# A change to a kernel

A Trainium2 kernel in raw Bass. Each change is traced through the code before it is run; then its result is given, and at the end why.

## The inputs

From the reference program:

~~~python
D_MODEL = 1024
BATCH = 1
SEQ = 256
DEPTH = 1
A_HEADS = 8
A_HEAD_DIM = 64
A_WIDTH = A_HEADS * A_HEAD_DIM
MOBA_BLOCK = 256
MOBA_TOPK = 3
MOBA_Q_CHUNK = 32
REL_BUCKETS = 32
REL_MAX_DIST = 128
B_HEADS = 8
B_HEAD_DIM = 64
B_WIDTH = B_HEADS * B_HEAD_DIM
DECAY_LORA = 64
AAA_LORA = 64
GATE_LORA = 160
GN_EPS = 64e-5
COL_A = 3 * A_WIDTH
COL_B = 3 * B_WIDTH + DECAY_LORA + AAA_LORA + GATE_LORA
COL_G = 2 * D_MODEL
TOTAL_IN = COL_A + COL_B + COL_G
PEER_HEADS = 8
PEER_NKEYS = 128
PEER_EXPERTS = PEER_NKEYS * PEER_NKEYS
PEER_TOPK = 16
PEER_QDIM = 256
PEER_HALF = PEER_QDIM // 2
PEER_CHUNK = 128
RMS_EPS = 1e-6
NEG = -1e30
kernel_name = 'moba_rwkv7_peer_hybrid'
_drawn_inputs = setup_inputs
def setup_inputs(seed: int = 0) -> dict:
    key = jax.random.key(seed)
    ks = jax.random.split(key, 26)
    f32 = jnp.float32
    L = DEPTH
    def nrm(k, shape, scale):
        return jax.random.normal(k, shape, f32) * scale
    ratio = jnp.arange(B_WIDTH, dtype=f32) / (B_WIDTH - 1)
    return {
        'x': nrm(ks[0], (BATCH, SEQ, D_MODEL), 1.0),
        'norm1_g': 1.0 + nrm(ks[1], (L, D_MODEL), 0.02),
        'w_in': nrm(ks[2], (L, D_MODEL, TOTAL_IN), D_MODEL ** -0.5),
        'rwkv_mu': jax.random.uniform(ks[3], (L, COL_B), f32),
        'w0': (-6.5 + 5.0 * ratio ** 0.85)[None, :] + nrm(ks[4], (L, B_WIDTH), 0.1),
        'w_lora_up': nrm(ks[5], (L, DECAY_LORA, B_WIDTH), 0.1),
        'a0': nrm(ks[6], (L, B_WIDTH), 0.1),
        'a_lora_up': nrm(ks[7], (L, AAA_LORA, B_WIDTH), AAA_LORA ** -0.5),
        'g_lora_up': nrm(ks[8], (L, GATE_LORA, B_WIDTH), GATE_LORA ** -0.5),
        'k_k': 0.85 + nrm(ks[9], (L, B_WIDTH), 0.05),
        'k_a': 1.0 + nrm(ks[10], (L, B_WIDTH), 0.05),
        'r_k': nrm(ks[11], (L, B_HEADS, B_HEAD_DIM), 0.1),
        'lnx_g': 1.0 + nrm(ks[12], (L, B_WIDTH), 0.02),
        'lnx_b': nrm(ks[13], (L, B_WIDTH), 0.02),
        'w_proj_a': nrm(ks[14], (L, A_WIDTH, D_MODEL), A_WIDTH ** -0.5),
        'w_proj_b': nrm(ks[15], (L, B_WIDTH, D_MODEL), B_WIDTH ** -0.5),
        'w_out': nrm(ks[16], (L, D_MODEL, D_MODEL), D_MODEL ** -0.5),
        'norm2_g': 1.0 + nrm(ks[17], (L, D_MODEL), 0.02),
        'peer_wq': nrm(ks[18], (L, D_MODEL, PEER_HEADS * PEER_QDIM), D_MODEL ** -0.5),
        'peer_subkeys': nrm(ks[19], (L, PEER_HEADS, 2, PEER_NKEYS, PEER_HALF), PEER_HALF ** -0.5),
        'peer_u': nrm(ks[20], (L, PEER_EXPERTS, D_MODEL), D_MODEL ** -0.5),
        'peer_v': nrm(ks[21], (L, PEER_EXPERTS, D_MODEL), 0.5),
        'rel_bias': nrm(ks[22], (A_HEADS, REL_BUCKETS), 0.5),
        'normf_g': 1.0 + nrm(ks[23], (D_MODEL,), 0.02),
    }
def setup_inputs(seed=0):
    import zlib
    import numpy as np
    out = dict(_drawn_inputs(seed))
    spreads = {}
    factors = {'lnx_g': 2.976, 'lnx_b': 2.873, 'normf_g': 2.902}
    for name, (base, spread) in spreads.items():
        noise = np.random.default_rng([zlib.crc32(name.encode()), seed]).standard_normal(out[name].shape)
        drawn = base * np.exp(spread * noise) if base else spread * noise
        out[name] = jnp.asarray(drawn.astype(out[name].dtype))
    for name, factor in factors.items():
        out[name] = (out[name] * factor).astype(out[name].dtype)
    return out
~~~

## The kernel

This version passes the check below. Parts that the changes do not touch are left out, as marked.

~~~python
import math
from contextlib import ExitStack
import concourse.bass as bass
from concourse import mybir
F32 = mybir.dt.float32
F32R = mybir.dt.float32r
F16 = mybir.dt.float16
U32 = mybir.dt.uint32
ALU = mybir.AluOpType
ACT = mybir.ActivationFunctionType
AX_X = mybir.AxisListType.X
P = 128
T = 256
# ... lines 14 to 18 left out
W = HEADS * HD
CT = W // P
# ... lines 21 to 25 left out
GATE_AT = [10, 12, 14] + list(range(30, 43))
U_QKV = 18
# ... lines 28 to 34 stand in the diff
LO_QUERY = 3
RMS_EPS = 1e-6
# ... lines 37 to 63 left out
def block_program(nc, x_t, w_in, w_proj, w_out, w_q, u_t, u_rows, v_t, vecs, gain_row, lora_wa, lora_g, rel_bias_t, bucket_onehot,
                  consts, subkeys_t, out):
    with ExitStack() as ctx:
        def sb(name, shape, dt=F32):
            return ctx.enter_context(nc.sbuf_tensor(name, shape, dt))
        def sem(name):
            return ctx.enter_context(nc.semaphore(name))
        arena_at = -(-nc.sbuf_base // 32) * 32
        arena = sb("arena", [P, P * T])
        xT = sb("xT", [P, KT, T])
        xb_at = -(-nc.sbuf_base // 32) * 32
        xb = sb("xb", [P, KT, 2, T], F32R)
        xh, xl = xb[:, :, 0, :], xb[:, :, 1, :]
# ... lines 77 to 114 left out
        PS = ctx.enter_context(nc.psum_tensor("PS", [P, 8, 512], F32))
# ... lines 116 to 119 left out
        blk = con[:, C_BLK:C_BLK + P]
# ... lines 121 to 138 left out
        def gate(m):
            if m < 4:
                return early_gates[:, m, :]
            if m < 7:
                return con[:, (C_M4 + T, C_M4 + 2 * T, C_NM1)[m - 4]:][:, 0:T]
            return area(3072 + T * (m - 7), T) if m < 10 else late_gates[:, m - 10, :]
        ob = nc.alloc_sbuf_tensor_at("ob", [P, 2, KT, T], F32R, offset=arena_at + 4 * 4096)
        oh, ol = ob[:, 0], ob[:, 1]
        R0 = 8192
# ... lines 148 to 160 left out
        mixw, mixg = area(R0 + 21504, 256, 1, T), area(R0 + 21760, 512, 2, T)
        kB, vB, rB = area(R0 + 16384, 1024, CT, T), area(R0 + 17408, 1024, CT, T), area(R0 + 18432, 1024, CT, T)
        mix = [mixw[:, 0, :]] + [kB[:, c, :] for c in range(CT)] + [mixg[:, c, :] for c in range(2)]
        mix += [rB[:, c, :] for c in range(CT)] + [vB[:, c, :] for c in range(CT)]
        rowsb = area(R0 + 1024, 512)
        relb = area(R0 + 1536, 8)
        lwa = area(R0 + 22528, 512)
        lg0 = area(R0 + 23040, 512)
        lg1 = area(R0 + 23552, 512)
        bonehot = area(R0 + 24064, 512)
        def slot(n):
            return area(R0 + 1024 * n, 1024, CT, T)
        gB, bonus, bh, kh, vtok = slot(0), slot(1), slot(4), slot(5), area(R0 + 6144, 1024, NT, W)
        KR = area(R0 + 2048, 2048, CT, 2, T)
        tokk = area(R0 + 7168, 512)
        tokb = area(R0 + 7680, 512)
        lw, aB = slot(8), slot(9)
        Lz = area(R0 + 10240, CT * 257, CT, 257)
        scan_ones, mids = PS[:, 3, T:2 * T], PS[:, 3, 0:20].rearrange("p (c n) -> p c n", n=5)
        fall_0 = area(R0 + 11524, 8, CT, NT)
        kk, k2 = area(R0 + 13324, 1024, CT, T), area(R0 + 14348, 1024, CT, T)
# ... lines 182 to 187 stand in the diff
        VT = [area(R0 + 19456, 512, 8, HD), area(R0 + 20480, 512, 8, HD)]
        P1, VA = area(R0 + 21504, 512, 8, HD), area(R0 + 22016, 512, 8, HD)
        Gs = area(R0 + 22528, 512)
        nSK = area(R0 + 23040, 1024, 2, 512)
# ... lines 192 to 197 stand in the diff
        row_tokens = area(P * TD + 3 * D + 2 * P, KT * TG, KT, TG)
        repeated = [xrep[:], area(P * TD + 4 * D, D)]
# ... lines 200 to 202 left out
        S = area(22528, 4096, 2, 16, P)
# ... lines 204 to 238 left out
        hi_made = sem("hi_made")
        lo_dve = sem("lo_made_by_vector")
        lo_pool = sem("lo_made_by_gpsimd")
# ... lines 242 to 252 stand in the diff
        xh_made, xl_dve, xl_pool = sem("xh_made"), sem("xl_made_by_vector"), sem("xl_made_by_gpsimd")
        inv_made, root_made = sem("inverse_made"), sem("root_made")
        kk_root, gn_root, kk_ps, kk_made = sem("kk_root"), sem("gn_root"), sem("kk_sums"), sem("kk_made")
        keep_made, mix_half, gates_bulk = sem("keep_made"), sem("mix_half"), sem("gates_bulk")
        eps_made, osq_made, on_made, oh_made = (sem("eps_made"), sem("o_squared"),
# ... lines 258 to 267 left out
        rkv_made, bon_ps, tok_ps, tok_sb = sem("rkv_made"), sem("bonus_ps"), sem("tok_ps"), sem("tok_sb")
# ... lines 269 to 273 left out
        kept = sem("unchanged_columns_kept")
        p1_act = sem("p1_copied_by_scalar")
# ... lines 276 to 281 stand in the diff
        qh_made, ql_made, h_kept, sums_made = (sem("query_high_made"), sem("query_low_made"), sem("h_kept"),
                                               sem("square_sums_made"))
# ... lines 284 to 291 left out
        halves_in, right_u, halves_u = (sem("halves_of_in_units_summed"),
# ... lines 293 to 308 left out
        def unit_bank(g):
            if g in MIX_AT:
                return MIX_AT.index(g) % 3
            return g % 2 if g >= U_QKV else 3
        def copied(g):
            return 2 + g + 1 - len([u for u in MIX_AT + list(range(26, 30)) if u <= g])
# ... lines 315 to 331 left out
        def _(sp):
            def load(src, j):
                sp.dma_start(raw[:, j, :], src).then_inc(landed[j], 16)
            for q in (0, 2, 3):
                sp.dma_start(xT[:, 2 * q:2 * q + 2, :], x_t[:, 2 * q:2 * q + 2, :]).then_inc(x_in[q], 16)
# ... lines 337 to 344 left out
            for g in range(RAW, U_PROJ):
                sp.wait_ge(unit_done, g - 3)
# ... lines 347 to 357 left out
            for g in range(U_PROJ, U_OUT):
                sp.wait_ge(unit_done, g - 3)
                load(w_proj[g - U_PROJ], g % 4)
            for g in range(U_OUT, U_Q):
                sp.wait_ge(unit_done, g - 3)
                load(w_out[g - U_OUT], g % 4)
            for g in range(U_Q, U_U):
                sp.wait_ge(unit_done, g - 3)
# ... lines 366 to 369 left out
            def load_expert(i, j):
                sp.wait_ge(unit_done, 4 * i + (U_U + j - 3))
# ... lines 372 to 401 left out
            for j in range(RAW):
                sp.wait_ge(unit_done, U_V + j - 3)
# ... lines 404 to 408 left out
            with sp.Fori(1, NKEYS // 8) as i:
                for j in range(2 * RAW):
                    sp.wait_ge(unit_done, 8 * i + (U_V + j - 7))
# ... lines 412 to 417 left out
        def _(pe):
# ... lines 419 to 423 left out
            def splits_ready(g, lo_sem, lo_count):
                pe.wait_ge(hi_made, g + 1)
                pe.wait_ge(lo_sem, lo_count)
            def product(ps, s, mh, ml, k0=0, k1=KT, tile_ready=None):
                for k in range(k0, k1):
                    if tile_ready:
                        tile_ready(k)
                    c = slice(P * k, P * k + P)
                    mm(ps, hi[:, s, c], mh[:, k, :], start=(k == k0), stop=False)
                    mm(ps, hi[:, s, c], ml[:, k, :], start=False, stop=False)
                    last = mm(ps, lo[:, s, c], mh[:, k, :], start=False, stop=(k == k1 - 1))
                return last
            def wide_product(bank, s, both, low_ready, tile_ready=None):
                for k in range(KT):
                    if tile_ready:
                        tile_ready(k)
                    mm(PS[:, bank, :], hi[:, s, P * k:P * k + P], both[:, k].rearrange("p s t -> p (s t)"), start=(k == 0),
                       stop=False, skip_group_check=True)
                pe.wait_ge(lo_pool, low_ready)
                for k in range(KT):
                    last = mm(PS[:, bank, 0:T], lo[:, s, P * k:P * k + P], both[:, k, 0, :], start=False, stop=(k == KT - 1),
                              skip_group_check=True)
                return last
# ... lines 447 to 461 left out
            pe.sem_inc(act_evac, 2)
            pe.sem_inc(hot_ps, 2)
            pe.wait_ge(ones_made, 2)
            for _ in range(16):
                mm(PS[:, 3, 0:224], warm[:, 0:P], warm[:, 0:224], start=True, stop=True)
            for q in range(4):
                pe.wait_ge(sq_dve, q + 1)
                for k in (2 * q, 2 * q + 1):
                    last = mm(PS[:, 7, 0:T], ones, sq[:, k, :], start=(k == 0), stop=(k == KT - 1))
            last.then_inc(ss_ps, 1)
            def low_last(g):
                pe.wait_ge(hi_made, g + 1)
# ... lines 474 to 482 left out
                else:
                    pe.wait_ge(lo_pool, g + 1 - LO_FIRST)
                for k in range(KT):
                    last = mm(PS[:, g, 0:T], lo[:, g, P * k:P * k + P], uh[:, k, :], start=False, stop=(k == KT - 1))
                last.then_inc(unit_done, 1)
# ... lines 488 to 490 left out
            def low_weights_last(g, mh, ml, tile_ready=None):
# ... lines 492 to 498 left out
                pe.wait_ge(lo_pool, g + 1 - LO_FIRST)
# ... lines 500 to 502 left out
            def in_unit(g, tile_ready=None):
                pe.wait_ge(hi_made, g + 1)
                before = [p for p in range(g) if unit_bank(p) == unit_bank(g) and p not in range(26, 30)]
                if before and before[-1] in WIDE:
                    pe.wait_ge(halves_in, WIDE.index(before[-1]) + 1)
                elif before and before[-1] in MIX_AT:
                    pe.wait_ge(mix_made, MIX_AT.index(before[-1]) + 1)
                elif before:
                    pe.wait_ge(act_evac, copied(before[-1]))
                if g == GATE_AT[0]:
                    pe.wait_ge(mid_made, 1)
                if g in WIDE:
                    wide_product(unit_bank(g), g % 4, xb, g + 1 - LO_FIRST).then_inc(unit_done, 1)
                elif g < PLAIN_UNITS:
                    low_weights_last(g, uh, ul).then_inc(unit_done, 1)
                else:
                    low_weights_last(g, xh, xl, tile_ready).then_inc(unit_done, 1)
# ... lines 520 to 529 left out
            for c in range(CT):
                col, o = slice(P * c, P * c + P), slice(T * (c % 2), T * (c % 2) + T)
                b = 3 + 2 * (c // 2)
                mm(PS[:, b, o], lwa[0:LORA, col], mixw[0:LORA, 0, :], start=True, stop=True)
                last = mm(PS[:, b + 1, o], lwa[LORA:P, col], mixw[LORA:P, 0, :], start=True, stop=True)
                if c % 2:
# ... lines 536 to 541 stand in the diff
                              stop=True)
                    if c % 2:
                        last.then_inc(done, 1)
# ... lines 545 to 548 left out
            head_sums(KK_BANKS, tmp, kk_ps)
# ... lines 550 to 556 left out
                if c % 2:
                    last.then_inc(g_lor_ps, 1)
# ... lines 559 to 567 stand in the diff
                for c in range(CT):
                    o, tokens = PS[:, bank, P * c:P * c + P], src[:, c, P * n:P * n + P]
# ... lines 570 to 572 left out
            for k in range(0, 16, 2):
# ... lines 574 to 583 left out
                if k % 4 == 2:
                    units(U_QKV + CT + k // 4)
            pe.wait_ge(tok_sb, 4)
            def value_unit(g):
                splits_ready(g, lo_pool, g + 1 - LO_FIRST)
                for k in (2 * (g - 26), 2 * (g - 26) + 1):
                    c = slice(W * (k % 2), W * (k % 2) + W)
                    for n in range(NT):
                        o, t = PS[:, 2 + n, :], slice(P * n, P * n + P)
                        mm(o, xh[:, k, t], hi[:, g % 4, c], start=(k == 0), stop=False)
                        mm(o, xl[:, k, t], hi[:, g % 4, c], start=False, stop=False)
                        last = mm(o, xh[:, k, t], lo[:, g % 4, c], start=False, stop=(k == KT - 1))
                last.then_inc(unit_done, 1)
# ... lines 597 to 603 stand in the diff
                if h == 3:
                    pe.wait_ge(xt_dve, 1)
# ... lines 606 to 612 left out
            def level_blocks(s):
                for m in (2 * (s % 4), 2 * (s % 4) + 1):
                    for d in range(2):
                        yield m, half_rows(d), 1 - d if s >= STEPS - 4 else d
# ... lines 617 to 679 left out
            for n in range(NT):
# ... lines 681 to 690 left out
                for c in range(CT):
                    for h in range(2):
                        right = slice(W // 2 * h + HD * c, W // 2 * h + HD * c + HD)
                        mm(PS[half_rows(h), 4, right], WT[half_rows(h), 4 * n + c, :], Gs[half_rows(h), right], start=True, stop=True)
                for c in range(CT):
                    for h in range(2):
                        right = slice(W // 2 * h + HD * c, W // 2 * h + HD * c + HD)
# ... lines 698 to 735 left out
            for h in range(HEADS):
                b, c = HD * (h % 2), h // 2
                o = PS[b:b + HD, 2 + c // 2, T * (c % 2):T * (c % 2) + T]
                mm(o, vtokA[:, 0, HD * h:HD * h + HD], PT01[:, h, :], start=True, stop=False)
# ... lines 740 to 747 stand in the diff
            pe.wait_ge(ob_made, 2)
            for g in range(U_PROJ, U_OUT):
# ... lines 750 to 769 stand in the diff
                late = 1 if first and j == 0 else 0
                for k in range(KT - late):
                    if tile_ready:
                        tile_ready(k)
                    mm(both_out, hi[:, w, P * k:P * k + P], ob[:, :, k, :], start=(k == 0), stop=False, skip_group_check=True)
                if first and j == 0:
                    pe.wait_ge(lo_dve, LO_FIRST + 1)
                elif first:
                    pe.wait_ge(lo_pool, U_Q - LO_FIRST + j)
                else:
                    pe.wait_ge(lo_dve, 4 * i + (U_Q + j + 1 + LO_DVE_Q))
                for k in range(KT):
                    if late and k == KT - 1:
                        tile_ready(k)
# ... lines 784 to 786 left out
                last.then_inc(unit_done, 1)
            pe.wait_ge(act_evac, ACT_IN + 2)
# ... lines 789 to 819 left out
            def expert_unit(i, j, tile_ready=None):
                pe.wait_ge(hi_made, 4 * i + (U_U + j + 1))
# ... lines 822 to 827 left out
                pe.wait_ge(lo_pool, 4 * i + (LO_POOL_IN + j + 1))
# ... lines 829 to 831 left out
                last.then_inc(unit_done, 1)
# ... lines 833 to 857 left out
            with pe.Fori(1, PICKS_AT + 1) as i:
                for j in range(4):
                    pe.wait_ge(act_evac, 4 * i + (evacs + 2 + j - 3))
# ... lines 861 to 866 left out
            with pe.Fori(PICKS_AT + 1, FIRST // 4) as i:
                for j in range(4):
                    pe.wait_ge(act_evac, 4 * i + (evacs + 2 + j - 3))
                    expert_unit(i, j)
            pe.wait_ge(picks_sb, 3)
            for j in range(4):
                pe.wait_ge(act_evac, evacs + 2 + FIRST + j - 3)
# ... lines 874 to 893 left out
            def value_ready(i, j):
                pe.wait_ge(hi_made, 8 * i + (U_V + j + 1))
# ... lines 896 to 957 left out
        def _(act):
            def make_hi(G, j):
                act.wait_ge(landed[j], 16 * G + 16)
                nc.scalar.copy(hi[:, j, :], raw[:, j, :]).then_inc(hi_made, 1)
# ... lines 962 to 966 left out
            def operand_high(n, k0=0, k1=KT):
                for k in range(k0, k1):
                    act.wait_ge(scaled, KT * n + (k if n else k | 1) + 1)
                    tokens = slice(0, TD) if n else slice(0, T)
                    nc.scalar.copy(joined[:, k, tokens], normed(n, k)[:, tokens]).then_inc(xh_made, 1)
            nc.scalar.dma_start(vec[:, 0:NVEC], vecs).then_inc(vec_in, 16)
            nc.scalar.dma_start(xT[:, 2:4, :], x_t[:, 2:4, :]).then_inc(x_in[1], 16)
            nc.scalar.preload_act_table(ACT.Sqrt)
            act.wait_ge(vec_in, 16)
# ... lines 976 to 981 left out
            act.wait_ge(ss_ps, 1)
# ... lines 983 to 987 left out
            nc.scalar.copy(PS[:, 7, 0:T], x_rms).then_inc(x_inv_made, 1)
            def finished(g):
# ... lines 990 to 994 left out
                else:
                    act.wait_ge(unit_done, g + 1)
# ... lines 997 to 1001 left out
            def evac(*gs):
                for g in gs:
                    c = (g - U_QKV) % CT
                    if g < U_QKV + CT:
                        nc.scalar.copy(query_reversed(qA[:, c, :]), finished(g).rearrange("p (n t) -> p n t", t=P)
                                       ).then_inc(act_evac, 1)
                    else:
                        nc.scalar.copy(kA[:, c, :], finished(g)).then_inc(act_evac, 1)
            def gate_evac(*gs):
                for g in gs:
                    nc.scalar.activation(gate(GATE_AT.index(g)), finished(g), ACT.Sigmoid).then_inc(act_evac, 1)
            def gate_copy(*gs):
                for g in gs:
                    nc.scalar.copy(gate(GATE_AT.index(g)), finished(g)).then_inc(act_evac, 1)
# ... lines 1016 to 1026 left out
            nc.scalar.copy(rowsb[0:HEADS, :], PS[0:HEADS, 3, :]).then_inc(rows_sb, 1)
# ... lines 1028 to 1050 left out
            for b in range(2):
                act.wait_ge(g_lor_ps, b + 1)
                nc.scalar.copy(gB[:, 2 * b:2 * b + 2, :].rearrange("p a b -> p (a b)"), PS[:, 4 + b, :]).then_inc(lor_g, 1)
# ... lines 1054 to 1080 left out
            gate_copy(14)
            falling(2, 3)
# ... lines 1083 to 1088 stand in the diff
                nc.scalar.copy(dst, PS[:, (6, 7, 2, 3)[n], :]).then_inc(tok_sb, 1)
            evac(*range(22, 26))
            act.wait_ge(mat_sb, 16)
            nc.scalar.copy(PS[:, 5, 0:4 * HD], con[:, C_NM1:C_NM1 + 4 * HD]).then_inc(masks_ps, 1)
            for g in range(26, 31):
                hi_ahead(g, 0, 0)
            act.wait_ge(unit_done, 30)
            for n in range(NT):
                nc.scalar.copy(vtokA[:, n, :], PS[:, 2 + n, :]).then_inc(vA_sb, 1)
# ... lines 1098 to 1102 left out
            def first_copied(s):
                act.wait_ge(p1_ps, s + 1)
                nc.scalar.copy(P1[:, pairs(s % 4), :], level_bank(s % 4)).then_inc(p1_act, 1)
            for h in range(4):
                exponential(h, 0)
            for s in range(STEPS):
                act.wait_ge(flip_ps, s + 1)
                nc.scalar.copy(W8[:, pairs(s % 4), :], level_bank(s % 4)).then_inc(flip_sb, 1)
                if s > STEPS - 8:
                    first_copied(s - 1)
                elif 1 <= s < 5:
# ... lines 1114 to 1125 left out
            def p_columns(*heads):
                for h in heads:
                    act.wait_ge(pt_ps, h + 1)
                    nc.scalar.copy(PT01[:, h, :], PS[:, 6 + h % 2, 0:T]).then_inc(pt_sb, 1)
                    nc.scalar.copy(PT2[:, h, :], PS[:, 6 + h % 2, T:T + P]).then_inc(pt_sb, 1)
# ... lines 1131 to 1143 left out
            act.wait_ge(act_evac, copied(30))
            nc.scalar.activation(early_gates[:], early_gates[:], ACT.Sigmoid).then_inc(gates_bulk, 1)
            act.wait_ge(o_ps, 1)
# ... lines 1147 to 1152 stand in the diff
            for b in range(2):
                act.wait_ge(var_ps, b + 1)
# ... lines 1155 to 1157 left out
            def output_high(b):
                act.wait_ge(on_made, b + 1)
                nc.scalar.copy(oh[:, 4 + 2 * b:6 + 2 * b, :].rearrange("p a b -> p (a b)"), PS[:, 6 + b, :]
                               ).then_inc(oh_made, 1)
            gate_copy(37, 38, 39)
            output_high(0)
# ... lines 1164 to 1170 stand in the diff
                if k + 1 < KT:
                    hi_ahead(g + 1, 0, 0)
                act.wait_ge(ysum_made, k + 1)
                nc.scalar.copy(xh[:, k, :], PS[:, PROJ_BANKS[k % 4], 0:T]).then_inc(yh_made, 1)
            for g in range(U_OUT, U_Q):
                k = g - U_OUT
                hi_ahead(g, 0, 0)
                h = PS[:, OUT_BANKS[k % 4], 0:T]
                act.wait_ge(h_made, k + 1)
                nc.scalar.activation(oh[:, k, :], h, ACT.Copy, scale=vec[:, V_N2 + k:V_N2 + k + 1]).then_inc(qh_made, 1)
                nc.scalar.copy(xT[:, k, :], h).then_inc(h_kept, 1)
            def query_evac(i, j, cast=True):
                if cast:
                    hi_ahead(U_Q, i, j)
                act.wait_ge(unit_done, 4 * i + (U_Q + j + 1))
                nc.scalar.copy(qT[:, 4 * i + j, :], PS[:, j, T:2 * T]).then_inc(act_evac, 1)
# ... lines 1187 to 1196 left out
            nc.scalar.copy(row_tokens, xn[:, :, TD:T]).then_inc(row_tokens_made, 1)
# ... lines 1198 to 1207 left out
            def right_copy(i, j):
                act.wait_ge(unit_done, 4 * i + (U_U + j + 1))
                nc.scalar.copy(coef[:, 4 * i + j, :], PS[:, U_BANKS[j], TD:2 * TD]).then_inc(right_u, 1)
            def first_half_gelu(i, j):
                act.wait_ge(halves_u, 4 * i + (j + 1))
                nc.scalar.activation(area(0, P * TD)[:, bass.ds(4 * TD * i + TD * j, TD)], PS[:, U_BANKS[j % 4], 0:TD],
                                     ACT.Gelu).then_inc(act_evac, 1)
# ... lines 1215 to 1256 left out
            def value_hi(i, j):
                arrival, before = value_landing(j % 8)
                act.wait_ge(arrival, 16 * (i + j // 8) + 16 * before + 16)
                nc.scalar.copy(hi[:, (U_V + j) % 4, :], value_raw(j % 8)).then_inc(hi_made, 1)
            def second_right_copy(i, j, last=False):
# ... lines 1262 to 1265 left out
                act.wait_ge(unit_done, 4 * i + (U_U + FIRST + j + 1))
                nc.scalar.copy(right2[:, j % 2, :], PS[:, U_BANKS[j], TD:2 * TD]).then_inc(right_u, 1)
            def second_half_gelu(i, j):
                act.wait_ge(halves_u, 4 * i + (FIRST + j + 1))
                h = PS[:, U_BANKS[j % 4], 0:TD]
                nc.scalar.activation(h, h, ACT.Gelu).then_inc(act_evac, 1)
# ... lines 1272 to 1284 left out
            for n in range(4 * final - 8, 4 * final):
# ... lines 1286 to 1289 left out
                if n == SECOND:
                    act.wait_ge(gates_used, SECOND + 2)
                    for u in range(2):
                        nc.scalar.copy(coef_slot(u)[:, 0:TD], coef[:, u, :]).then_inc(gh_made, 1)
            early_dots, late_dots = COLUMNS[1], COLUMNS[0]
            def make_gh(i, j):
                act.wait_ge(unit_done, 4 * i + (U_V + j - 3))
                nc.scalar.copy(coef_slot(4 + j)[:, 0:TD], coef[:, 4 * i + j, :]).then_inc(gh_made, 1)
# ... lines 1298 to 1350 left out
        def _(pool):
            def make_lo(base, i, j):
                pool.wait_ge(hi_made, 4 * i + (base + j + 1))
                w = (base + j) % 4
                nc.gpsimd.tensor_tensor(lo[:, w, :], raw[:, w, :], hi[:, w, :].bitcast(F32),
                                        ALU.subtract).then_inc(lo_pool, 1)
            def operand_low():
                for k in range(XL_POOL):
                    pool.wait_ge(xh_made, KT + k + 1)
                    nc.gpsimd.tensor_tensor(joined[:, k, TD:2 * TD], xn[:, k, 0:TD], joined[:, k, 0:TD].bitcast(F32),
                                            ALU.subtract).then_inc(xl_pool, 1)
# ... lines 1362 to 1411 left out
        def _(dve):
            steps = [0]
            def link(ins):
                steps[0] += 1
                ins.then_inc(dve_step, 1)
                dve.wait_ge(dve_step, steps[0])
            V = nc.vector
            def make_lo(base, i, j):
                w = (base + j) % 4
                dve.wait_ge(hi_made, 4 * i + (base + j + 1))
                V.tensor_tensor(lo[:, w, :], raw[:, w, :], hi[:, w, :].bitcast(F32),
                                ALU.subtract).then_inc(lo_dve, 1)
            def per_channel(a):
                return vec[:, a:a + 1]
            def rms_inverse(dst, src, inv):
                link(V.tensor_scalar(dst, src, 1.0 / D, RMS_EPS, ALU.mult, ALU.add))
                V.reciprocal(dst, dst).then_inc(inv, 1)
            def rms_scale(n, gain, bank, k0=0, k1=KT):
                if n:
                    dve.wait_ge(rms_ps, 1)
                for k in range(k0, k1):
                    V.scalar_tensor_tensor(out=normed(n, k), in0=xT[:, k, :], scalar=per_channel(gain + k),
                                           in1=PS[:, bank, 0:T], op0=ALU.mult, op1=ALU.mult).then_inc(scaled, 1)
            def operand_low(n, k0, k1):
                for k in range(k0, k1):
                    dve.wait_ge(xh_made, KT * n + (k if n else k | 1) + 1)
                    cols = TD if n else T
                    V.tensor_tensor(joined[:, k, cols:2 * cols], normed(n, k)[:, 0:cols], joined[:, k, 0:cols].bitcast(F32),
                                    ALU.subtract).then_inc(xl_dve, 1)
            V.memset(warm[:].bitcast(F32), 1.0).then_inc(ones_made, 1)
            V.memset(ones, 1.0).then_inc(ones_made, 1)
            V.memset(lg1, 0.0).then_inc(dve_step, 1)
            V.memset(relb[0:64, :], NEG).then_inc(dve_step, 1)
            steps[0] += 2
            V.memset(gn_eps, GN_EPS).then_inc(eps_made, 1)
# ... lines 1447 to 1453 stand in the diff
                        v, right = kA[:, g - U_QKV - CT, :], PS[:, unit_bank(g), T:2 * T]
                    dve.wait_ge(act_evac, copied(g))
                    V.tensor_tensor(v, right, v, ALU.add).then_inc(halves_in, 1)
            def expert_halves(i, j):
                dve.wait_ge(right_u, 4 * i + (j + 1))
                left = PS[:, U_BANKS[j], 0:TD]
                V.tensor_tensor(left, left, coef[:, 4 * i + j, :], ALU.add).then_inc(halves_u, 1)
# ... lines 1461 to 1467 left out
            def square_x(q):
                dve.wait_ge(x_in[q], 16)
                x2 = xT[:, 2 * q:2 * q + 2, :]
                V.tensor_tensor(sq[:, 2 * q:2 * q + 2, :], x2, x2, ALU.mult).then_inc(sq_dve, 1)
            def split_low(*ks):
                for k in ks:
                    dve.wait_ge(uh_made, k + 1)
                    V.scalar_tensor_tensor(out=ul[:, k, :], in0=xT[:, k, :], scalar=per_channel(V_N1 + k),
                                           in1=uh[:, k, :].bitcast(F32), op0=ALU.mult, op1=ALU.subtract).then_inc(ul_made, 1)
# ... lines 1477 to 1485 left out
            dve.wait_ge(vec_in, 16)
            V.tensor_scalar(vec[:, V_KEEP:V_KEEP + NMIX], vec[:, V_MU:V_MU + NMIX], -1.0, 1.0, ALU.mult,
                            ALU.add).then_inc(keep_made, 1)
            def rescale(g):
                dve.wait_ge(unit_done, g + 1)
                V.tensor_tensor(PS[:, unit_bank(g), 0:T], PS[:, unit_bank(g), 0:T], x_rms, ALU.mult).then_inc(unit_scaled, 1)
            def mix_in(*gs):
                for g in gs:
# ... lines 1494 to 1496 left out
                    V.scalar_tensor_tensor(out=mix[g][:, 1:T], in0=PS[:, unit_bank(MIX_AT[g]), 0:T - 1], scalar=per_channel(V_MU + g),
                                           in1=mix[g][:, 1:T], op0=ALU.mult, op1=ALU.add).then_inc(mix_made, 1)
# ... lines 1499 to 1555 left out
            link(V.scalar_tensor_tensor(out=k2, in0=k2, scalar=1.0, in1=kB, op0=ALU.add, op1=ALU.mult))
# ... lines 1557 to 1559 left out
            for c in range(CT):
                last = V.scalar_tensor_tensor(out=rk[:, c, :], in0=rB[:, c, :], scalar=per_channel(V_RK + c),
                                              in1=k2[:, c, :], op0=ALU.mult, op1=ALU.mult)
            last.then_inc(rkv_made, 1)
# ... lines 1564 to 1571 left out
            V.tensor_tensor(turn(KR[:, :, 0, :])[..., 1:P], fall[..., 0:P - 1], turn(kk)[..., 1:P], ALU.mult)
            V.tensor_tensor(KR[:, :, 0, 0:T:P], kk[:, :, 0:T:P], fall_0, ALU.mult)
# ... lines 1574 to 1579 stand in the diff
            dve.wait_ge(mix_made, NMIX)
            for b in range(2):
# ... lines 1582 to 1585 left out
            dve.wait_ge(rkv_made, 2)
# ... lines 1587 to 1589 left out
            for k in range(16):
# ... lines 1591 to 1594 left out
                if k % 4 == 3:
                    unit_halves(U_QKV + CT + k // 4)
# ... lines 1597 to 1601 left out
            for d in range(2):
                last = V.tensor_tensor(S8[half_rows(d)].rearrange("p (n c) t -> p n c t", n=2),
                                       triangle(0)[half_rows(d), :, :, half_rows(d)],
                                       triangle(1)[half_rows(d), :, :, half_rows(d)], ALU.add)
# ... lines 1606 to 1612 left out
            for h in range(HEADS):
                dve.wait_ge(sc_ps, h + 1)
                V.scalar_tensor_tensor(out=Sb[:, h, :], in0=PS[:, S_BANKS[h % 4], 0:384], scalar=HD ** -0.5,
                                       in1=Sb[:, h, :], op0=ALU.mult, op1=ALU.add).then_inc(sc_sb, 1)
# ... lines 1617 to 1650 left out
            for n in range(NT):
                dve.wait_ge(g_ps, n + 1)
                V.tensor_copy(Gs.rearrange("p (a b) -> p a b", a=2), PS[:, 2:4, 0:T]).then_inc(g_sb, 1)
                if n:
                    for c in range(CT):
                        V.scalar_tensor_tensor(out=bonus[:, c, :], in0=bonus[:, c, :], scalar=per_channel(V_LB + c),
                                               in1=gB[:, c, :], op0=ALU.add, op1=ALU.mult)
# ... lines 1658 to 1673 left out
            for b in range(2):
                dve.wait_ge(osq_made, b + 1)
# ... lines 1676 to 1681 stand in the diff
                link(V.tensor_copy(heads[0], o))
                V.tensor_tensor(heads[1], o, heads[0].bitcast(F32), ALU.subtract).then_inc(oa_made, 1)
# ... lines 1684 to 1690 stand in the diff
            for b in range(2):
                V.tensor_tensor(half_bank(b), half_bank(b), bonus[:, 2 * b:2 * b + 2, :], ALU.add).then_inc(on_made, 1)
            for b in range(2):
# ... lines 1694 to 1699 stand in the diff
                                ALU.subtract).then_inc(y_made, 1)
            dve.wait_ge(act_evac, 2 + ACT_IN)
            dve.wait_ge(gates_bulk, 2)
            for k in range(KT):
                pa, pb = PS[:, PROJ_BANKS[k % 4], 0:T], PS[:, PROJ_BANKS[k % 4], T:2 * T]
                dve.wait_ge(unit_done, U_PROJ + k + 1)
                yb = xn[:, k % 2, :]
                V.tensor_tensor(pa, pa, gate(k), ALU.mult)
                link(V.tensor_tensor(yb, pb, gate(KT + k), ALU.mult))
                V.tensor_tensor(pa, pa, yb, ALU.add).then_inc(ysum_made, 1)
# ... lines 1710 to 1712 left out
            def query_low(k):
                dve.wait_ge(qh_made, k + 1)
                dve.wait_ge(h_kept, k + 1)
                V.scalar_tensor_tensor(out=ol[:, k, :], in0=PS[:, OUT_BANKS[k % 4], 0:T], scalar=per_channel(V_N2 + k),
                                       in1=oh[:, k, :].bitcast(F32), op0=ALU.mult, op1=ALU.subtract).then_inc(ql_made, 1)
            def square(k):
                h = PS[:, OUT_BANKS[k % 4], 0:T]
                dve.wait_ge(h_kept, k + 1)
                V.tensor_tensor(sq[:, k, :], h, xT[:, k, :], ALU.mult).then_inc(sq_made, 1)
# ... lines 1722 to 1727 stand in the diff
                    query_low(k - 1)
                if k == 6:
# ... lines 1730 to 1732 left out
            def query_halves(i, j):
                dve.wait_ge(act_evac, 4 * i + (2 + ACT_IN + j + 1))
                q = qT[:, 4 * i + j, :]
                V.tensor_tensor(q, PS[:, j % 4, 0:T], q, ALU.add).then_inc(halves_q, 1)
            dve.wait_ge(sq_made, KT)
            V.tensor_reduce(gt[:], sq.rearrange("p k t -> p t k"), AX_X, ALU.add).then_inc(sums_made, 1)
# ... lines 1739 to 1761 left out
            for n in range(NT):
# ... lines 1763 to 1835 left out
                V.tensor_tensor(b3, b3, best_ps.unsqueeze(2).to_broadcast([P, HEADS, TOPK]),
                                ALU.subtract).then_inc(shift_made, 1)
# ... lines 1838 to 1845 left out
            V.scalar_tensor_tensor(out=staged[tail_tokens, 0, :].bitcast(U32), in0=i2s[tail_tokens, 1, :], scalar=float(NKEYS),
                                   in1=i1s[tail_tokens, 1, :], op0=ALU.mult, op1=ALU.add).then_inc(staged_made, 1)
            dve.wait_ge(picks_made, 1)
            V.tensor_copy(staged[tail_tokens, 1, :], bvs[tail_tokens, 1, :]).then_inc(staged_made, 1)
            for taker, n in zip(takers, GROUPS):
                V.tensor_reduce(taker, ident.rearrange("p (q t) -> p t q", t=n), AX_X, ALU.add).then_inc(taker_made, 1)
# ... lines 1852 to 2021 left out
OUT_BANKS = [2, 3, 4, 5]
# ... lines 2023 to 2027 left out
def shape_constants(np):
# ... lines 2029 to 2040 left out
    low, even = lower_left(1), (r // 2 % 2 == 0)[None, :]
# ... lines 2042 to 2119 left out
~~~

## The check

Each version is built for the chip and then run in the instruction-level simulator with its race detector on. The run must end, and the outputs must be finite and agree with the reference within bounds. A version can fail by a data race, a semaphore race, a deadlock, NaN or inf, wrong values, a read of memory that it has not written, or a refusal by the build. The simulator fills memory that was never written with NaN and refuses most reads of bytes that still belong to an earlier tile. The race detector takes semaphore waits and drains, with what follows from them, as order. Queue order serves between TensorE's matmuls and transposes, except in the row-tile case below; on another engine it does not order a compute instruction's write after an earlier compute instruction's read, whatever the distance. It also counts as data races, when nothing orders them, two engines on one PSUM bank and 32-partition quadrant, reads included; two matmuls from different row tiles of one tiling mode into one bank and quadrant; and two Pool instructions in which different Q7 cores both read or both write the same 16 partitions, the cores being counted from each operand's start partition. A wait on an engine's compute instruction covers its earlier compute instructions. Most reads of SBUF or PSUM bytes last written under another tensor's name are refused, padding included.

## Change 1, to the kernel above

~~~diff
--- before.py
+++ after.py
@@ -28,7 +28,7 @@
 ACT_IN = 2 * CT + NB_GATE
 U_PROJ = NMIX + ACT_IN + CT
 LO_FIRST = 1
-WIDE = list(range(18, 26))
+WIDE = list(range(18, 26)) + list(range(37, 43))
 PLAIN_UNITS = 6
 NKEYS = 128
 TOPK = 16
@@ -182,6 +182,9 @@
         grow = PS[:, 4:6, :].rearrange("p b (c t) -> p (b c) t", c=2)
         fall = PS[:, 6:8, :].rearrange("p b (c n t) -> p (b c) n t", c=2, n=2)
         tmp, rk = area(R0 + 19456, 1024, CT, T), area(R0 + 20480, 1024, CT, T)
+        blk_bonus = nc.alloc_sbuf_tensor_at("blk_bonus", [P, P], F32R, offset=arena_at + 4 * (R0 + 22528))
+        rk_high = nc.alloc_sbuf_tensor_at("rk_high", [P, CT, T], F32R, offset=arena_at + 4 * (R0 + 8192))
+        rk_low = nc.alloc_sbuf_tensor_at("rk_low", [P, CT, T], F32R, offset=arena_at + 4 * (R0 + 20480))
         mats = area(R0 + 8192, 8192, 16, 4, P)
         S32 = area(R0 + 16896, 512, 8, HD)
         S8, W8, WT = area(R0 + 16384, 512, 8, HD), area(R0 + 17408, 512, 8, HD), area(R0 + 18432, 512, 8, HD)
@@ -192,6 +195,9 @@
         ST = area(R0 + 24064, 512, 2, CT, HD)
         turned = area(R0 + 4096, 512, CT, P)
         rstd, osq = area(R0 + 17408, 1024, CT, T), area(R0 + 18432, 1024, CT, T)
+        blk_var = nc.alloc_sbuf_tensor_at("blk_var", [P, P], F32R, offset=arena_at + 4 * (R0 + 21504))
+        osq_high = nc.alloc_sbuf_tensor_at("osq_high", [P, CT, T], F32R, offset=arena_at + 4 * (R0 + 19456))
+        osq_low = nc.alloc_sbuf_tensor_at("osq_low", [P, CT, T], F32R, offset=arena_at + 4 * (R0 + 20480))
         coef = area(0, P * TD, P, TD)
         rows_at = [area(P * TD + D * n, D) for n in ROW_BLOCKS]
         staged = area(P * TD + 3 * D, 2 * P, 2, P)
@@ -242,11 +248,10 @@
         unit_done = sem("unit_multiplied")
         act_evac = sem("act_evacuated")
         dve_step = sem("dve_step")
-        act_step = sem("act_step")
         const_in, mask_in = sem("const_in"), sem("mask_in")
         x_in = [sem(f"x_in{q}") for q in range(4)]
-        vec_in, ones_made, sq_act, sq_dve, ss_ps = (sem("vec_in"), sem("ones_made"), sem("x_squared_by_scalar"),
-                                                    sem("x_squared_by_vector"), sem("x_square_sums"))
+        vec_in, ones_made, sq_dve, ss_ps = (sem("vec_in"), sem("ones_made"), sem("x_squared_by_vector"),
+                                            sem("x_square_sums"))
         uh_made, ul_made, x_root, unit_scaled = sem("uh_made"), sem("ul_made"), sem("x_root"), sem("unit_scaled")
         x_inv_made, x_rms_made = sem("x_inverse_made"), sem("x_rms_kept")
         sq_made, ss_made, rms_ps, scaled = sem("sq_made"), sem("ss_made"), sem("rms_spread"), sem("scaled")
@@ -276,6 +281,7 @@
         p1_ps, p1_sb, x_ps, x_sb = sem("p1_ps"), sem("p1_sb"), sem("x_ps"), sem("x_sb")
         g_ps, g_sb, sk_ps, sk_sb, st_ps, st_sb = (sem("g_ps"), sem("g_sb"), sem("sk_ps"), sem("sk_sb"), sem("st_ps"),
                                                   sem("st_sb"))
+        head_high, head_low = sem("head_terms_high_made"), sem("head_terms_low_made")
         o_ps, var_ps, ob_made = sem("o_ps"), sem("var_ps"), sem("ob_made")
         y_made, h_made = sem("y_made"), sem("h_made")
         ysum_made, yh_made = sem("gated_sum_made"), sem("y_high_made")
@@ -536,6 +542,12 @@
                     last.then_inc(lor_ps, 1)
             units(5)
             in_unit(6, low_part_made(0))
+            def head_sums_of_parts(banks, ones_at, high, low):
+                for c in range(CT):
+                    o = PS[:, banks[c // 2], T * (c % 2):T * (c % 2) + T]
+                    mm(o, ones_at[:], high[:, c, :], start=True, stop=False)
+                    last = mm(o, ones_at[:], low[:, c, :], start=False, stop=True)
+                    yield c, last
             def head_sums(banks, src, done):
                 for c in range(CT):
                     last = mm(PS[:, banks[c // 2], T * (c % 2):T * (c % 2) + T], blk, src[:, c, :], start=True,
@@ -559,9 +571,10 @@
             units(*range(9, U_QKV + CT))
             pe.wait_ge(rkv_made, 2)
             pe.wait_ge(lor_g, 2)
-            for c in range(CT):
-                last = mm(PS[:, 4 + c // 2, T * (c % 2):T * (c % 2) + T], blk, rk[:, c, :], start=True, stop=True)
-            last.then_inc(bon_ps, 1)
+            pe.wait_ge(head_low, 1)
+            for c, last in head_sums_of_parts((4, 5), blk_bonus, rk_high, rk_low):
+                if c == CT - 1:
+                    last.then_inc(bon_ps, 1)
             pe.wait_ge(mix_made, NMIX)
             pe.wait_ge(act_evac, copied(GATE_AT[2]))
             for bank, src, n in ((6, vB, 0), (7, vB, 1), (2, kh, 0), (3, bh, 0)):
@@ -597,7 +610,7 @@
             for g in range(26, 29):
                 value_unit(g)
             pe.wait_ge(mat_sb, 16)
-            pe.wait_ge(halves_in, len(WIDE))
+            pe.wait_ge(halves_in, 2 * CT)
             for h in range(HEADS):
                 b, c = HD * (h % 2), h // 2
                 bank = S_BANKS[h % 4]
@@ -740,8 +753,10 @@
                 last = mm(o[:, P:T], vtokA[:, 1, HD * h:HD * h + HD], PT2[:, h, :], start=False, stop=True)
                 if h % 4 == 3:
                     last.then_inc(oa_ps, 1)
-            pe.wait_ge(osq_made, 2)
-            head_sums((4, 5), osq, var_ps)
+            pe.wait_ge(head_low, 3)
+            for c, last in head_sums_of_parts((4, 5), blk_var, osq_high, osq_low):
+                if c % 2:
+                    last.then_inc(var_ps, 1)
             units(*range(37, U_PROJ))
             evacs = ACT_IN
             pe.wait_ge(oa_made, 2)
@@ -750,20 +765,20 @@
                 k = g - U_PROJ
                 splits_ready(g, lo_pool, g + 1 - LO_FIRST)
                 if k == 2:
-                    pe.wait_ge(act_evac, 2 + evacs)
+                    pe.wait_ge(halves_in, len(WIDE))
                 if k >= 4:
                     pe.wait_ge(y_made, k - 3)
                 product(PS[:, PROJ_BANKS[k % 4], 0:T], g % 4, oh, ol, 0, 4)
                 product(PS[:, PROJ_BANKS[k % 4], T:2 * T], g % 4, oh, ol, 4, 8).then_inc(unit_done, 1)
             for g in range(U_OUT, U_Q):
                 k = g - U_OUT
-                splits_ready(g, lo_pool, g + 1 - LO_FIRST)
+                pe.wait_ge(hi_made, g + 1)
                 if k >= 4:
                     pe.wait_ge(ql_made, k - 3)
                     pe.wait_ge(sq_made, k - 3)
                     pe.wait_ge(h_kept, k - 3)
-                product(PS[:, OUT_BANKS[k % 4], 0:T], g % 4, xh, xl,
-                        tile_ready=(lambda k: pe.wait_ge(y_made, k + 1)) if k == 0 else None).then_inc(unit_done, 1)
+                wide_product(OUT_BANKS[k % 4], g % 4, xb, g + 1 - LO_FIRST,
+                             tile_ready=(lambda k: pe.wait_ge(y_made, k + 1)) if k == 0 else None).then_inc(unit_done, 1)
             def query_unit(i, j, tile_ready=None, first=False):
                 pe.wait_ge(hi_made, 4 * i + (U_Q + j + 1))
                 w, both_out = (U_Q + j) % 4, PS[:, j, :].rearrange("p (s t) -> p s t", s=2)
@@ -1083,6 +1098,9 @@
             mix_evac(12, 13)
             nc.scalar.activation(small[:, 48:52], small[:, 52:56], ACT.Exp, scale=decay).then_inc(e_made, 1)
             mix_evac(14)
+            act.wait_ge(rkv_made, 1)
+            nc.scalar.copy(blk_bonus[:], blk)
+            nc.scalar.copy(rk_high[:], rk).then_inc(head_high, 1)
             evac(18, 19, 20, 21)
             for n, dst in enumerate((vtok[:, 0, :], vtok[:, 1, :], tokk, tokb)):
                 act.wait_ge(tok_ps, n + 1)
@@ -1147,6 +1165,10 @@
             for b in range(2):
                 nc.scalar.activation(osq[:, 2 * b:2 * b + 2, :].rearrange("p a b -> p (a b)"), PS[:, 6 + b, :],
                                      ACT.Square).then_inc(osq_made, 1)
+            nc.scalar.copy(blk_var[:], blk)
+            for b in range(2):
+                act.wait_ge(osq_made, b + 1)
+                nc.scalar.copy(osq_high[:, 2 * b:2 * b + 2, :], osq[:, 2 * b:2 * b + 2, :]).then_inc(head_high, 1)
             gate_evac(36)
             nc.scalar.preload_act_table(ACT.Sqrt)
             act.wait_ge(eps_made, 1)
@@ -1164,7 +1186,7 @@
             output_high(1)
             gate_copy(40, 41, 42)
             hi_ahead(U_PROJ, 0, 0)
-            act.wait_ge(act_evac, copied(42))
+            act.wait_ge(halves_in, len(WIDE))
             nc.scalar.activation(late_gates, late_gates, ACT.Sigmoid).then_inc(gates_bulk, 1)
             for g in range(U_PROJ, U_OUT):
                 k = g - U_PROJ
@@ -1447,7 +1469,9 @@
             V.memset(rms_eps, RMS_EPS).then_inc(eps_made, 1)
             def unit_halves(*gs):
                 for g in gs:
-                    if g < U_QKV + CT:
+                    if g in GATE_AT:
+                        v, right = gate(GATE_AT.index(g)), PS[:, unit_bank(g), T:2 * T]
+                    elif g < U_QKV + CT:
                         v, right = query_reversed(qA[:, g - U_QKV, :]), PS[:, unit_bank(g), T:2 * T]
                         right = right.rearrange("p (n t) -> p n t", t=P)
                     else:
@@ -1574,6 +1598,8 @@
             mix_in(13)
             V.tensor_tensor(turn(KR[:, :, 1, :]), fall, turn(rB), ALU.mult).then_inc(rkv_made, 1)
             mix_in(14)
+            dve.wait_ge(head_high, 1)
+            V.tensor_tensor(rk_low[:], rk, rk_high[:].bitcast(F32), ALU.subtract).then_inc(head_low, 1)
             unit_halves(18, 19, 20, 21)
             dve.wait_ge(rows_out, 16)
             dve.wait_ge(bon_ps, 1)
@@ -1676,6 +1702,10 @@
                 last = V.tensor_tensor(half_bank(b), half_bank(b), gB[:, 2 * b:2 * b + 2, :], ALU.mult)
             link(last)
             for b in range(2):
+                dve.wait_ge(head_high, b + 2)
+                V.tensor_tensor(osq_low[:, 2 * b:2 * b + 2, :], osq[:, 2 * b:2 * b + 2, :],
+                                osq_high[:, 2 * b:2 * b + 2, :].bitcast(F32), ALU.subtract).then_inc(head_low, 1)
+            for b in range(2):
                 dve.wait_ge(oa_ps, b + 1)
                 o = query_reversed(PS[:, 2 + b, :])
                 heads = [t[:, 2 * b:2 * b + 2, :].rearrange("p a (n t) -> p (a n) t", t=P) for t in (oh, ol)]
@@ -1684,7 +1714,10 @@
             for b in range(2):
                 dve.wait_ge(gn_root, b + 1)
                 last = V.reciprocal(rstd[:, 2 * b:2 * b + 2, :], rstd[:, 2 * b:2 * b + 2, :])
+                if b == 0:
+                    unit_halves(37)
             link(last)
+            unit_halves(38)
             for b in range(2):
                 last = V.tensor_tensor(half_bank(b), half_bank(b), rstd[:, 2 * b:2 * b + 2, :], ALU.mult)
             link(last)
@@ -1694,6 +1727,7 @@
                 dve.wait_ge(oh_made, b + 1)
                 V.tensor_tensor(ol[:, 4 + 2 * b:6 + 2 * b, :], half_bank(b), oh[:, 4 + 2 * b:6 + 2 * b, :].bitcast(F32),
                                 ALU.subtract).then_inc(ob_made, 1)
+            unit_halves(39, 40, 41, 42)
             def y_low(k):
                 dve.wait_ge(yh_made, k + 1)
                 V.tensor_tensor(xl[:, k, :], PS[:, PROJ_BANKS[k % 4], 0:T], xh[:, k, :].bitcast(F32),
@@ -1722,6 +1756,7 @@
             for k in range(KT):
                 h = PS[:, OUT_BANKS[k % 4], 0:T]
                 dve.wait_ge(unit_done, U_OUT + k + 1)
+                link(V.tensor_tensor(xT[:, k, :], PS[:, OUT_BANKS[k % 4], T:2 * T], xT[:, k, :], ALU.add))
                 V.tensor_tensor(h, xT[:, k, :], h, ALU.add).then_inc(h_made, 1)
                 if k:
                     square(k - 1)
~~~

### Trace

1. The diff, hunk by hunk.
- `WIDE` gains units 37..42.
- New F32R names: `blk_bonus` (R0+22528, 128 columns), `rk_high` (R0+8192, 1024), `rk_low` (R0+20480, 1024), `blk_var` (R0+21504, 128), `osq_high` (R0+19456, 1024) and `osq_low` (R0+20480, 1024).
- Semaphores `act_step` and `sq_act` go; `head_high` and `head_low` come.
- PE: `head_sums_of_parts` replaces the fp32 sums for bonus and variance (banks 4, 5). The attention wait becomes `2 * CT`. At k == 2 PE waits `halves_in`. The out units use `wide_product` on banks 2..5.
- ACT: copies for both splits, and the late sigmoid waits `halves_in`.
- DVE: low parts, `unit_halves` for 37..42, and an extra add into `xT` per out unit.

2. Constants. `mix` has 1+4+2+4+4 = 15 entries and `GATE_AT` has 3+13 = 16, so ACT_IN = 24, U_PROJ = 15+24+4 = 43 and `len(WIDE)` = 14. `copied(42)` = 2+43-(15+4) = 26 = 2+ACT_IN. The attention wait of 8 is the old count. Gate indexes of 37..42 are 10..15, all in `late_gates`, columns 0..5.

3. Does the bonus split deadlock? ACT passes `mix_evac(14)`, then waits `rkv_made` 1. DVE posts that at the last `rk` write, before `mix_in(13)`. DVE then reaches `dve.wait_ge(head_high, 1)`, having needed only ACT's `mix_evac` copies and its activations that post `e_made`, which ACT issues earlier. PE runs units 9..21 first. Unit 20 wants `halves_in` 1, from `unit_halves(18)`, which follows the `head_high` wait; nothing there needs unit 20. Then PE takes `head_low` 1. The chain runs forward only.

4. Are the bonus bytes free?
- `blk_bonus` lies on `lwa`. Its PE readers posted `lor_ps` before the decay and a-terms behind `k2` and `rk`, so `rkv_made` 1 is later.
- `rk_high` lies on `lw` (slot 8). `lw` feeds the `Lz` scan; ACT's `falling(2,3)` already stands before the new copies, and `KR` reads `fall` and `fall_0`. The scan lines are not printed, but that order puts them earlier.
- `mats` starts at the same bytes. DVE waits `bon_ps` 1 before its 16-trip loop, and `bon_ps` sits on the last matmul of these sums, behind every one reading `rk_high`, so the overwrite is ordered.

5. Is `rk_low` over `rk` sound? The operation reads and writes the same address per element, and the Trainium skill's VectorE page gives `tensor_tensor` no two-port mode, so no half runs ahead. ACT's read of `rk` is closed by `head_high`. The DVE read of `rk` is ordered after its write by rkv_made → ACT → head_high. Nothing printed reads `rk` afterwards; `VT[1]` comes later, under its own write.

6. PE operands: both F32R, output fp32 in PSUM. `blk_bonus` is written under its own name by the ACT instruction ahead of the one posting `head_high`, and a wait on that covers it. ACT's read of `con` follows `kk_ps` through `rkv_made`. For each c, a group starts and stops before the next start in that bank, so clearing the bank's bits costs no partial sum. A rounded high part plus remainder keeps precision; block entries are plain constants.

7. Variance. ACT squares into `osq`, posting `osq_made` 1, 2; it waits each before `osq_high`, giving `head_high` 2, 3. DVE waits b+2 = 2, 3 and posts `head_low` 2, 3. PE waits 3 after its attention products, which do not need those subtractions. Overlays: `osq_high` on `VT[0]`, `osq_low` on `VT[1]`, `blk_var` on `P1`. These belong to the inverse levels, which feed the chunk products ending in `o_ps`; ACT stands behind `act.wait_ge(o_ps, 1)`. `osq` itself ends at R0+19456, adjacent to `osq_high`. Lines 148 to 160, with other names, are left out.

8. Late units by hand.
- 37, bank 1: the previous is 35, waits `copied(35)`. 38, bank 0: waits `copied(36)`.
- ACT, after `var_ps` 1 and 2, runs `gate_copy(37, 38, 39)`.
- 39 wants `halves_in` 9. DVE does 37 after reciprocal b=0, needing only `copied(37)`. ACT reached that without DVE beyond that point.
- 40 wants 10: `unit_halves(38)` after the link.
- 41 wants 11: `unit_halves(39)`, after both `oh_made` waits. ACT's `output_high(0)` and `(1)` follow the copy of 39, which PE can finish.
- 42 wants 12: the half of 40, needing `copied(40)`. Units 41 and 42 close with 13 and 14.
No cycle appears.

9. Could those halves collide on a bank? ACT reads bank 1 for 37, DVE after `copied(37)`, PE rewrites after `halves_in` 9. Bank 0 alternates alike. The add has one PSUM input. ACT's in-place sigmoid waits 14, which implies its own copies through DVE, and DVE reads gates after `gates_bulk` 2. PE at k == 2 waits 14, stronger than the old 26, and DVE reaches 14 without unit 45.

10. The inserted `unit_halves(37)` sits between two reciprocals; `link(last)` still attaches to b=1 and its wait covers b=0. The multiply by `rstd` is ordered.

11. Out units. First trip, bank 2: tile k waits `y_made` k+1, then 512 columns of `xb[:, k]`, then `lo_pool` 51 for g = 51, then lo·xh into 0:T. Left holds hi·xh + lo·xh, right hi·xl, the same three terms. DVE after `unit_done` 52 links `xT += right`, then h = xT + left, and posts `h_made`. ACT overwrites `xT` only after that. Middle trip k=4: `ql_made`, `sq_made`, `h_kept` at 1 all follow the right-half read. Last k=7, bank 5, waits 4 alike.

12. Does the DVE write to `xT` race old reads? DVE's own reads from norm 1 precede many links, and ACT's produced operands PE consumed before this `unit_done`. The add is counted once, since `h` then reads the linked sum. `square` uses `xT` only after `h_kept`.

13. Removed semaphores: printed PE code waits only `sq_dve` 1..4 for the squares, and no printed line uses `act_step` or `sq_act`. ACT lines 976 to 981 are left out, so this stays unseen.

14. Later phases reuse the F32R regions under arena names. `Gs` is fully copied before reading; printed `row_tokens` and `coef` pieces are written first. `VT` writers are left out.

15. Weighing: every new wait is met and every printed overwrite has an order. The riskiest new access is `rk_high` on `lw` and under `mats`, closed by `dve.wait_ge(bon_ps, 1)` after PE's `head_low` wait. Unseen buffers behind the variance overlays are the remaining doubt. The forecast is a pass.

Verdict before the run: it passes the check (chance of passing: 80 in 100).

### Result

The version passed the check. It also gave the right result on a Trainium2 chip.

## Why change 1 passed

A near version failed with a data race:

~~~text
PsumBankConflict: PSUM bank conflict (core 0): PE WRITE(PS) and the earlier DVE READ(PS) both use PSUM bank 0, partitions 0-31, and nothing orders them: the earlier instruction is DVE instruction #245 and engine PE is only synchronized with DVE instructions through #243.
Prior Instruction I-7244 : DVE TensorTensor wait:S[act_evacuated]>=26 out=[dt.float32@arena_set+1280:[[32768, 128], [1, 256]]] in=[dt.float32@PS_set+256:[[4096, 128], [1, 256]], dt.float32@arena_set+1280:[[32768, 128], [1, 256]]] op=AluOpType.add  update:S[halves_of_in_units_summed]++1
[cut]
~~~

From that version to this one:

~~~diff
--- before.py
+++ after.py
@@ -766,5 +766,5 @@
                 splits_ready(g, lo_pool, g + 1 - LO_FIRST)
                 if k == 2:
-                    pe.wait_ge(act_evac, 2 + evacs)
+                    pe.wait_ge(halves_in, len(WIDE))
                 if k >= 4:
                     pe.wait_ge(y_made, k - 3)
~~~

The easiest place to break was the handover of PSUM bank 0 from gate unit 42 to the projection units. Change 1 puts 42 in `WIDE`, so the bank's last reader is no longer ScalarE's copy but VectorE's add in `unit_halves(39, 40, 41, 42)`, which reads `PS[:, unit_bank(g), T:2 * T]`. For 42 that is bank 0, offset 256, written into `late_gates` column 5.

The near version kept `pe.wait_ge(act_evac, 2 + evacs)` at k == 2. That is 26, the count the add itself waits for, so it lets PE and the add start together. Its message names the add by `wait:S[act_evacuated]>=26`, `PS_set+256` and `arena_set+1280` (5 × 256). PE was covered only through #243, which fits unit 40's add: `in_unit(42)` waits `halves_in` 12, leaving 41 and 42 uncovered.

`pe.wait_ge(halves_in, len(WIDE))` waits for 14, the add of unit 42. In the kernel before the change 42 was not wide; ScalarE's copy was the last reader, so 26 sufficed. The rule, two engines on one bank and quadrant need an order, is in the message and in the Trainium skill's PSUM page. That page measured TensorE-write against VectorE-read as a collision on trn2; the near version on a chip was not run.

The trace in hindsight. The forecast was right. Step 9 decided it: "PE at k == 2 waits 14, stronger than the old 26", with 14 reachable without unit 45. It did not name bank 0 or the add of 42 as what the old wait would miss, and step 15 ranked `rk_high` as riskier. `PROJ_BANKS` is left out, so the bank at k == 2 is known from the message only. The pass settles for this run the doubts of step 7 (overlays), step 13 (removed semaphores) and step 14 (`VT` writers), which rested on left-out lines.

To carry over. When a change adds a later reader on another engine to a PSUM bank, move every wait that frees the bank to that reader's semaphore, including waits of the next phase, and check that its count reaches the last such reader.
